# A change to a kernel

A Trainium2 kernel in raw Bass. Each change is traced through the code before it is run; then its result is given, and at the end why.

## The inputs

From the reference program:

~~~python
D_MODEL = 1024
BATCH = 1
SEQ = 512
DEPTH = 1
EPS = 1e-6
CONV_WIDTH = 4
N_BRANCHES = 3
GMLP_WIDTH = D_MODEL
GMLP_GROUPS = 8
GMLP_GROUP_DIM = GMLP_WIDTH // GMLP_GROUPS
GMLP_CHUNK = 128
LRU_WIDTH = D_MODEL
LRU_HEADS = 8
LRU_HEAD_DIM = LRU_WIDTH // LRU_HEADS
LRU_C = 8.0
SSD_WIDTH = D_MODEL
SSD_HEAD_DIM = 64
SSD_HEADS = SSD_WIDTH // SSD_HEAD_DIM
SSD_GROUPS = 4
SSD_HEADS_PER_GROUP = SSD_HEADS // SSD_GROUPS
SSD_STATE = 128
SSD_CHUNK = 128
SSD_CONV_DIM = SSD_WIDTH + 2 * SSD_GROUPS * SSD_STATE
MLP_HIDDEN = 4 * D_MODEL
GMLP_IN = 2 * GMLP_WIDTH
LRU_IN = 2 * LRU_WIDTH
SSD_IN = SSD_WIDTH + SSD_CONV_DIM + SSD_HEADS
GATE_IN = N_BRANCHES * D_MODEL
D_IN = GMLP_IN + LRU_IN + SSD_IN + GATE_IN
SPLIT_POINTS = (GMLP_IN,
                GMLP_IN + LRU_IN,
                GMLP_IN + LRU_IN + SSD_WIDTH,
                GMLP_IN + LRU_IN + SSD_WIDTH + SSD_CONV_DIM,
                GMLP_IN + LRU_IN + SSD_IN)
DEPTH_2 = 2
MEM_LEN = 256
D_FF = 2816
def setup_inputs(seed=0):
    out = dict(first_inputs(seed))
    for name, value in second_inputs(seed + 1).items():
        if name != "x":
            out[name + "_2"] = value
    return out
def setup_inputs(seed=0):
    import zlib
    import numpy as np
    out = dict(_drawn_inputs(seed))
    spreads = {}
    factors = {'lru_b_r': 5.982,
     'lru_b_i': 3.912,
     'ffn1_norm_2': 5.429,
     'mix_norm_2': 3.491,
     'conf_dw_b_2': 6.214,
     'conf_ln_g_2': 36.245,
     'conf_ln_b_2': 36.623,
     'xa_norm_2': 8.0,
     'mem_norm_2': 8.0,
     'ffn2_norm_2': 8.0,
     'final_norm_2': 32.283}
    for name, (base, spread) in spreads.items():
        noise = np.random.default_rng([zlib.crc32(name.encode()), seed]).standard_normal(out[name].shape)
        drawn = base * np.exp(spread * noise) if base else spread * noise
        out[name] = __import__('jax').numpy.asarray(drawn.astype(out[name].dtype))
    for name, factor in factors.items():
        out[name] = (out[name] * factor).astype(out[name].dtype)
    return out
~~~

## The kernel

This version passes the check below. Parts that the changes do not touch are left out, as marked.

~~~python
from contextlib import ExitStack
import numpy as np
import concourse.bass as bass
from concourse import mybir
P = 128
S = 512
D = 1024
KT = D // P
NB = S // P
MEM = 256
EPS = 1e-6
LN_EPS_2 = 1e-5
# ... lines 13 to 21 left out
F32 = mybir.dt.float32
# ... lines 23 to 37 left out
for _b, _items in enumerate(BATCHES):
# ... lines 39 to 48 left out
for _l in range(2):
    for _i, _n in enumerate(FFN_PARTS):
        PHASES += [(f"f1u{_l}{_i}", _n, 8), (f"f1d{_l}{_i}", 4, _n)]
    PHASES += [(f"kidx{_l}", 1, 8), (f"qidx{_l}", 1, 8), (f"conv{_l}", 5, 8), (f"q{_l}", 2, 8), (f"k{_l}", 2, 8), (f"vv{_l}", 2, 8),
               (f"xk{_l}", 4, 8), (f"xv{_l}", 4, 8),
               (f"mwo{_l}", 4, 8), (f"xq{_l}", 4, 8), (f"xo{_l}", 4, 8)]
    for _i, _n in enumerate(FFN_PARTS):
        PHASES += [(f"f2u{_l}{_i}", _n, 8), (f"f2d{_l}{_i}", 4, _n)]
P0, NPAIR, KTS = {}, {}, {}
_at = 0
for _name, _n, _k in PHASES:
    P0[_name], NPAIR[_name], KTS[_name] = _at, _n, _k
# ... lines 61 to 63 left out
INDEX = 68
ONE_PANEL = [P0[f"kidx{_l}"] for _l in range(2)]
BY_TOKEN = [P0[f"{_n}{_l}"] + _i for _n in ("vv", "xv") for _l in range(2) for _i in range(NPAIR[f"{_n}{_l}"])]
BANK = {}
# ... lines 68 to 106 left out
class Signal:
    marks = {}
    def __init__(self, sem, name):
        self.sem, self.name, self.n = sem, name, 0
    def mark(self, *key):
        self.n += 1
        Signal.marks[self.name, key] = self.n
        return 1
    def at(self, *key):
        return Signal.marks.get((self.name, key), 1)
HALF = S // 2
# ... lines 118 to 126 left out
def build_program(nc, A, out):
    names = [n for n, _, _ in PHASES]
    last_pair = TOTAL - 1
    with ExitStack() as ctx:
        def sb(name, shape, dt=F32):
            return ctx.enter_context(nc.sbuf_tensor(name, shape, dt))
        def sem(name):
            return ctx.enter_context(nc.semaphore(name))
        def signal(name):
            return Signal(sem(name), name)
        raw = sb("raw", [P, 2, KT, 256])
        w_hi = sb("w_hi", [P, 2, KT, P], F32R)
        w_lo = sb("w_lo", [P, 2, KT, P], F32R)
        xn_hi = sb("xn_hi", [P, KT * S], F32R)
        xn_lo = sb("xn_lo", [P, KT * S], F32R)
        y_hi = sb("y_hi", [P, KT * S], F32R)
# ... lines 143 to 153 stand in the diff
        stat = sb("stat", [P, S])
        rstd = sb("rstd", [P, S])
        small = sb("small", [P, 256])
        size = 37 * S + 8
        arena_at = (nc.sbuf_base + 31) // 32 * 32
        arena = sb("arena", [P, size])
# ... lines 160 to 171 left out
        def at(off, *shape):
            n = int(np.prod(shape))
            assert off + n <= size, (off, shape, size)
            v = arena[:, off:off + n]
            if len(shape) == 1:
                return v
            dims = "abcd"[:len(shape)]
            return v.rearrange(f"p ({' '.join(dims)}) -> p {' '.join(dims)}", **dict(zip(dims[:-1], shape[:-1])))
# ... lines 180 to 184 left out
        B = [ctx.enter_context(nc.psum_tensor(f"B{i}", [P, S], F32)) for i in range(4)] + G
        s_load = [sem("s_load0"), sem("s_load1")]
        s_whi, s_wlo = sem("s_weights_hi"), sem("s_weights_lo")
        s_mm, s_free = sem("s_panels_multiplied"), sem("s_pairs_evacuated")
# ... lines 189 to 194 left out
        full = signal("s_bank_full")
        norm_a, norm_v = signal("s_norm_act"), signal("s_norm_vector")
        sum_hi_a, sum_lo_v = signal("s_summands_hi"), signal("s_summands_lo")
        turn_a, turn_v = signal("s_turned_out_act"), signal("s_turned_out_vector")
        gmlp_v, gmlp_a, gmlp_p = signal("s_gmlp_vector"), signal("s_gmlp_act"), signal("s_gmlp_pool")
        lru_v, lru_a = signal("s_lru_vector"), signal("s_lru_act")
        xbc_v, xbc_a = signal("s_xbc_vector"), signal("s_xbc_act")
        ssd_v, ssd_a = signal("s_ssd_vector"), signal("s_ssd_act")
# ... lines 203 to 209 stand in the diff
        values_a, values_v = signal("s_memory_values_hi"), signal("s_memory_values_lo")
        xa_v, xa_a = signal("s_cross_vector"), signal("s_cross_act")
        s_dve, s_act = sem("s_vector_chain"), sem("s_act_chain")
        s_row, s_rows_out = [sem(f"s_head_row{i}") for i in range(2)], sem("s_rows_out")
        loads_free = signal("s_loads_free")
        block_p = signal("s_block_product")
        sum_v, op_a, op_v = signal("s_weight_block_sum"), signal("s_weight_block_hi"), signal("s_weight_block_lo")
        seed_a, gone_v = signal("s_bank_seeded"), signal("s_block_evacuated")
        square_a = signal("s_fp32_square")
        mix_v, mix_a, mix_lo_v = signal("s_token_mix"), signal("s_token_mix_hi"), signal("s_token_mix_lo")
        T = S
# ... lines 221 to 240 left out
        acs = rstd
# ... lines 242 to 256 left out
        sincos = at(4 * T, 2, T)
# ... lines 258 to 262 left out
        qi = arena[:, 14 * T:16 * T]
        ki = arena[:, 16 * T:17 * T]
        kw = arena[0:INDEX, 21 * T:22 * T]
        twofold = arena[0:64, 18 * T:18 * T + 2 * P].rearrange("p (a b) -> p a b", a=2)
# ... lines 267 to 273 stand in the diff
        cv = [at((35 + k) * T, T) for k in range(2)]
        score, work = at(29 * T, T), at(30 * T, T)
        relus = [at(31 * T, T), at(32 * T, T)]
        bias = [qcausal, tmp(0, 2 * P), at(26 * T + 64, 3 * P), work]
        p_tiles, pt_tiles = [at(x * T, T) for x in (31, 28, 29)], [at(x * T, T) for x in (32, 27)]
        o_tok = rstd
        p_sums, p_inverse = small[:, 16:32], small[:, 32:48]
        sincos_r = at(33 * T, 2, T)
# ... lines 282 to 287 left out
        def source(name, i):
# ... lines 289 to 305 left out
            if name[:2] == "ga" or name == "gb":
                return two(w_in, i * P + (F_GATE + "abc".index(name[1]) * D), A["w_branch_" + name[1]][0], i * P)
# ... lines 308 to 319 left out
            if name[0] == "f":
                layer, part = int(name[3]), int(name[4])
                k0 = sum(FFN_PARTS[:part]) * P
# ... lines 323 to 327 left out
            if n == "kidx":
# ... lines 329 to 331 left out
            first = {"conv": 0, "q": 1280, "k": 1792, "vv": 2304, "qidx": 2816}
# ... lines 333 to 339 left out
        steps = [(b, hh) for b in range(NB) for hh in range(HEADS2)]
        MIX = ("kidx", "qidx", "conv", "q", "k", "vv")
        first_panel = {x: 2 * (P0[x + "0"] - P0["kidx0"]) for x in MIX}
        rotations = {3: [("ki", 0)], 4: [("qi", 0), ("qi", 1)]}
# ... lines 344 to 356 stand in the diff
        def raw_part(n, k):
            part = raw[:, n % 2, 4 * k:4 * k + 4, :] if n in BY_TOKEN else raw[:, n % 2, :, k * P:(k + 1) * P]
            return part.rearrange("p a b -> p (a b)") if n in BY_TOKEN else part
        def weights_part(w, n, k):
# ... lines 361 to 373 left out
        adds = {x: a for a, x in enumerate(x for x in products if x[1])}
# ... lines 375 to 386 left out
        def inner_of(name):
            return (xn_hi, xn_lo) if side_of(name) else (y_hi, y_lo)
        def norm_buffers(r):
            return (y_hi, y_lo) if 6 <= r <= 10 else (xn_hi, xn_lo)
# ... lines 391 to 396 stand in the diff
            return G[2 * (P0[f"xo{l}"] % 2) + k]
        def kv_bank(l, k):
            return G[2 * (P0[f"xk{l}"] % 2) + k]
        def query_finished(i):
# ... lines 401 to 431 left out
        def accumulators(name, i):
            late = (P0[name] - 1) % 2
            x, extra = (B[BANK.get((key, name, i), 0)] for key in ("blocks", "extra"))
# ... lines 435 to 455 left out
        def ssd_pe(pe, take, turn, panel_of_gb):
            rows_in, rest_in = (0,), (1, 2, 3, 6, 7, 0)
            def row(hh):
                g, r = hh // 4, hh % 4
                bank = take(("row", g, r), (ssd_v, ("seg", g, r)), rows_in)
                pe.matmul(bank[:, :], ident[0:16, hh:hh + 1].to_broadcast([16, P]), acs[0:16, :],
                          start=True, stop=True).then_inc(full.sem, full.mark("row", g, r))
            row(0)
            for g in range(4):
# ... lines 465 to 470 left out
                bank = take(("cb", g), (ssd_v, ("cb", g)), rest_in)
# ... lines 472 to 478 left out
                for o in range(2):
                    bank = take(("st", g, o), (ssd_v, ("st", g, o)), rest_in)
# ... lines 481 to 484 left out
                for r in range(4):
                    if r % 2 == 0:
                        bank = take(("y", g, r // 2), (ssd_v, ("y", g, r // 2)), rest_in)
# ... lines 488 to 495 left out
                    if r % 2:
                        if r == 1:
                            pe.wait_ge(ssd_v.sem, ssd_v.at("st", g, 1))
                        carried = take(("carried", g, r // 2), (ssd_v, ("carried", g, r // 2)),
# ... lines 500 to 504 left out
        def dsa_pe(pe, l, take, turn, half_kv, rotate, part_of_mixed):
            other = 4 + 2 * (1 - P0[f"xk{l}"] % 2)
            score_in, turned_in, sums_in, out_in = (2, 3, other + 1), (other,), (0,), ((1,), (0,))
            def scores(s):
                b, hh = steps[s]
                w = (b + 1) * P
                if b == 0:
                    pe.wait_ge(rope_v.sem, rope_v.at("tile", l, "k", hh // 2))
                pair_banks = [take(("s", l, s + x), (dsa_v, ("s", l, s + x)), score_in) for x in range(2)]
# ... lines 514 to 518 left out
            def sums(step):
                bank = take(("cln", l, step), (conv_v, ("stat", l, step)), sums_in)
# ... lines 521 to 526 left out
            for i in range(-3, len(steps)):
# ... lines 528 to 537 left out
                if i >= 0:
# ... lines 539 to 541 left out
                    if hh == 0:
                        obank = take(("o", l, b), (dsa_v, ("o", l, b)), out_in[b % 2])
                    pe.wait_ge(dsa_a.sem, dsa_a.at("pt", l, i))
# ... lines 545 to 550 left out
                if 0 <= i + 1 < len(steps):
                    pe.wait_ge(dsa_a.sem, dsa_a.at("exp", l, i + 1))
                    turn(("p", l, i + 1), [att_p(i + 1)[:, t * P:(t + 1) * P] for t in range(steps[i + 1][0] + 1)],
                         (dsa_a, ("pt", l, i + 1)), turned_in)
# ... lines 555 to 560 left out
        def cross_pe(pe, l, take, turn, half_query, part_of_output):
# ... lines 562 to 606 left out
        def _(pe):
# ... lines 608 to 616 left out
            def take(key, until, among=None):
                if among:
                    b = among[banks.get(among, 0) % len(among)]
                    banks[among] = banks.get(among, 0) + 1
                else:
                    b = banks["next"] % banks["count"]
                    banks["next"] += 1
                if banks["until"][b] is not None:
                    s_, k_ = banks["until"][b]
                    pe.wait_ge(s_.sem, s_.at(*k_))
                banks["until"][b] = until
                BANK[key] = b
                return B[b]
# ... lines 630 to 633 left out
            def turn(key, blocks, until, among=None):
# ... lines 635 to 638 left out
                m.then_inc(full.sem, full.mark(*key))
# ... lines 640 to 729 left out
            def by_tile(sig, key, panel_=0):
                def ready(k, kt):
                    if k == panel_:
                        pe.wait_ge(sig.sem, sig.at(*key, kt))
# ... lines 734 to 786 left out
            def mix(groups):
                pe.wait_ge(gmlp_v.sem, gmlp_v.at("normed", NB - 1))
                for g in groups:
                    bank = take(("mix", g), (gmlp_v, ("mixed", g)))
# ... lines 791 to 795 left out
            def lru_gates(jj):
# ... lines 797 to 799 left out
                for g in range(2):
                    bank = take(("ri", jj, g), (lru_a, ("ri", jj, g)))
# ... lines 802 to 812 left out
            def memory_values(l, i, k, n, half):
# ... lines 814 to 820 left out
                for kt in (4 * k + 2 * half, 4 * k + 2 * half + 1):
                    w = slice(kt % 4 * 256, kt % 4 * 256 + 256)
                    for t in range(2):
                        x = slice(kt * S + t * P, kt * S + (t + 1) * P)
                        for o, (a, c) in enumerate(((hi, w_hi), (hi, w_lo), (lo, w_hi))):
# ... lines 826 to 829 left out
            def half_kv(l, x):
# ... lines 831 to 843 left out
                for kt in range(4 * (x % 2), 4 * (x % 2) + 4):
                    if x < 2:
                        pe.wait_ge(norm_v.sem, norm_v.at("mem_lo", l, kt))
                    for t, (a, b) in enumerate(((w_hi, hi), (w_hi, lo), (w_lo, hi))):
# ... lines 848 to 851 left out
            def half_query(l, x):
                i, k, n = x // 4, x % 4 // 2, P0[f"xq{l}"] + x // 4
                if x % 2 == 0:
                    if i == 0:
                        take(("query", l, k), (xa_v, ("q", l, 0)), (2 + k,))
# ... lines 857 to 864 left out
                for kt in range(4 * (x % 2), 4 * (x % 2) + 4):
                    if x < 2:
                        pe.wait_ge(norm_v.sem, norm_v.at("lo", 6 + 5 * l, kt))
                    for t, (a, b) in enumerate(((w_hi, hi), (w_hi, lo), (w_lo, hi))):
# ... lines 869 to 872 left out
            def part_of_mixed(l, k, tiles):
# ... lines 874 to 881 left out
                for kt in tiles:
                    if kt < 2:
                        pe.wait_ge(conv_v.sem, conv_v.at("lo", l, kt))
                    for t, (a, b) in enumerate(((w_hi, hi), (w_hi, lo), (w_lo, hi))):
# ... lines 886 to 889 left out
            def part_of_output(l, k, tiles):
# ... lines 891 to 898 left out
                for kt in tiles:
                    pe.wait_ge(xa_v.sem, xa_v.at("lo", l, kt))
                    for t, (a, b) in enumerate(((w_hi, hi), (w_hi, lo), (w_lo, hi))):
# ... lines 902 to 917 left out
            ssd_pe(pe, take, turn, panel_of_gb)
            wide(False)
            def group_sums(g):
                bank = take(("zsum", g), (z_v, ("var", g)))
# ... lines 922 to 933 left out
            def both_sums(i, k):
                if (i, k) == (0, 0):
                    norm_pe(2)
                    bank = take(("norm", 4), (norm_v, ("var", 4)))
# ... lines 938 to 947 left out
            def out_first_half(i, k):
                if (i, k) == (2, 1):
                    pe.wait_ge(norm_a.sem, norm_a.at("gained", 3))
                    for t in range(NB):
# ... lines 952 to 968 stand in the diff
                for i in range(2):
                    n = P0[f"vv{l}"] + i
                    pe.wait_ge(s_free, n - 1)
                    for k in range(2):
                        pe.wait_ge(s_wlo, 2 * n + k + 1)
                        for b in range(NB):
                            bank = G[2 * (n % 2) + b // 2][:, 256 * (b % 2):256 * (b % 2) + 256]
                            for kt in range(4 * k, 4 * k + 4):
                                x = slice(kt * S + b * P, kt * S + (b + 1) * P)
                                w = slice(kt % 4 * 256, kt % 4 * 256 + 256)
                                for t, (a, c) in enumerate(((hi, w_hi), (hi, w_lo), (lo, w_hi))):
# ... lines 980 to 984 left out
            def between_panels(l, p):
                if p == 0:
                    norm_pe(5 + 5 * l)
                if p == 3:
                    pe.wait_ge(s_free, P0[f"kidx{l}"] + 1)
                    turn(("w_tok", l), [kw[:, t * P:(t + 1) * P] for t in range(NB)], (rope_v, ("w_tok", l)))
                    bank = take(("rstd_tok", l), (rope_v, ("rstd_tok", l)))
                    pe.wait_ge(rope_v.sem, rope_v.at("rstd", l))
                    for t in range(NB):
                        m = pe.matmul(bank[:, t:t + 1], rstd[:, t * P:(t + 1) * P], ident[:, 0:1], start=True, stop=True)
                    m.then_inc(full.sem, full.mark("rstd_tok", l))
                for key in rotations.get(p, ()):
                    rotate(l, key)
                if p in index_heads:
                    b, heads = index_heads[p]
                    w = (b + 1) * P
                    pe.wait_ge(rope_v.sem, rope_v.at("tile", l, "qi", 1))
                    for i in heads:
                        o = 64 * (i % 2)
                        bank = take(("idx", l, b, i), (dsa_a, ("idx", l, b, i)))
                        pe.matmul(bank[:, 0:w], cut(qi, i // 2)[o:o + 64, b * P:(b + 1) * P], ki[o:o + 64, 0:w],
                                  start=True, stop=True).then_inc(full.sem, full.mark("idx", l, b, i))
            for l in range(2):
                def ffn(f, r):
                    for part in range(3):
                        first, last = (f, l, part) == ("f1", 0, 0), (f, l, part) == ("f2", 1, 2)
                        gemm(f"{f}u{l}{part}", normed_for(f"{f}u{l}{part}"), ready=None if part else by_tile(norm_v, ("lo", 2 if first else r)),
                             after=memory if (f, l, part) == ("f1", 0, 1) else None if part else both_sums if first else sums_after_first(r),
                             unroll=(f, l, part) == ("f1", 0, 1))
                        if part < 2:
                            blocks(f"{f}d{l}{part}")
                            continue
                        gemm(f"{f}d{l}{part}", inner_of(f"{f}d{l}{part}"), ready=y_ready(BASE[f"{f}d{l}{part}"][2], FFN_PARTS[part]),
# ... lines 1018 to 1022 left out
                n = P0[f"kidx{l}"]
                hi, lo = normed_for(f"kidx{l}")
                pe.wait_ge(s_free, n - 1)
                pe.wait_ge(s_wlo, 2 * n + 2)
                for kt in range(KT):
                    pe.wait_ge(norm_v.sem, norm_v.at("lo", r + 1, kt))
                    for t, (a, b) in enumerate(((key_hi, hi), (key_hi, lo), (key_lo, hi))):
# ... lines 1030 to 1036 left out
                dsa_pe(pe, l, take, turn, half_kv, rotate, part_of_mixed)
# ... lines 1038 to 1046 left out
                cross_pe(pe, l, take, turn, half_query, part_of_output)
# ... lines 1048 to 1052 left out
            bank = take(("norm", 14), (norm_v, ("var", 14)))
# ... lines 1054 to 1064 left out
        def ssd_act(act, link, after_panel_of_gb):
            for g in range(4):
# ... lines 1067 to 1071 left out
                def exponentials(r):
# ... lines 1073 to 1078 left out
                    part = slice(64 * (r % 2), 64 * (r % 2) + 64)
                    act.activation(head_exp[r // 2][part, :], row_of(g, r)[part, :], ACT.Exp)\
# ... lines 1081 to 1092 left out
        def sum_hi(act, what, value, *key):
            act.activation(parts_of_sum(what)[0], value, ACT.Copy).then_inc(sum_hi_a.sem, sum_hi_a.mark(what, *key))
# ... lines 1095 to 1114 left out
        def dsa_act(act, l, prep, product):
# ... lines 1116 to 1133 left out
            for i in range(-2, len(steps)):
                s, p = i + 2, kv_finished(i)
                if s < len(steps):
# ... lines 1137 to 1139 left out
                    act.activation(att_p(s)[:, 0:w], att_p(s)[:, 0:w], ACT.Exp, scale=-1.0, bias=small[:, s % 4:s % 4 + 1],
                                   accum_out=p_sums[:, c:c + 1]).then_inc(dsa_a.sem, dsa_a.mark("exp", l, s))
# ... lines 1142 to 1150 left out
                if 0 <= s < len(steps):
# ... lines 1152 to 1155 left out
                    act.activation(att_pt(s)[:, 0:w], B[BANK.get(("p", l, s), 0)][:, 0:w], ACT.Copy)\
                       .then_inc(dsa_a.sem, dsa_a.mark("pt", l, s))
# ... lines 1158 to 1222 left out
        def _(act):
# ... lines 1224 to 1372 left out
            def seed(name, i, which):
# ... lines 1374 to 1379 left out
                dst, value = {"y": (y, x), "z": (z, x), "w": (w, z)}[which]
# ... lines 1381 to 1456 left out
            act.dma_start(consts[:, :], A["consts"]).then_inc(s_const, 16)
# ... lines 1458 to 1465 left out
            act.wait_ge(norm_v.sem, norm_v.at("rstd", 0))
# ... lines 1467 to 1695 left out
            def sines(i):
                if i in (2, 4):
                    c = i // 2 - 1
                    act.wait_ge(trig_v.sem, trig_v.at("angle", c))
                    act.activation(sincos[:, c, :], ang[2 + c], ACT.Sin).then_inc(trig_a.sem, trig_a.mark(c))
            for l in range(2):
                def ffn(f, r):
                    for part in range(3):
                        swiglu(f"{f}u{l}{part}", None if part else r, {1: memory, 2: sines}.get(part) if (f, l) == ("f1", 0) else None)
                        if part < 2:
                            blocks(f"{f}d{l}{part}")
                        elif (f, l) == ("f1", 0) or f == "f1":
                            follow(f"{f}d{l}{part}", r + 1, "mix_norm_2", 8 * l)
                        elif l == 0:
                            follow(f"{f}d{l}{part}", 9, "ffn1_norm_2", 8)
                        else:
                            follow(f"{f}d{l}{part}", 14, more_of=gained)
# ... lines 1713 to 1715 left out
                for p, (name, i, k) in enumerate(mix):
                    n = P0[f"{name}{l}"] + i
                    prep(n, n % 2, LANDED[n + 1], k)
                    if p == 0:
                        for x, m in enumerate((ident, rot)):
                            for o in range(2):
                                ins = act.activation(twofold[:, x, 64 * o:64 * o + 64], m[0:64, 0:64], ACT.Copy)
                        ins.then_inc(dsa_a.sem, dsa_a.mark("twofold", l))
# ... lines 1724 to 1726 left out
                        act.wait_ge(conv_v.sem, conv_v.at("gate", l, k))
                        act.activation(tmp(4 + k), tmp(4 + k), ACT.Sigmoid).then_inc(conv_a.sem, conv_a.mark("gate", l, k))
                    if name in ("qidx", "q", "k"):
                        if k == 0:
# ... lines 1731 to 1739 stand in the diff
                    if name == "vv" and k == 1:
# ... lines 1741 to 1746 stand in the diff
                                                 ACT.Copy, scale=rstd_tok[:, b:b + 1])
                        ins.then_inc(s_free, 1)
                    if p in index_heads:
                        b, heads = index_heads[p]
                        w = (b + 1) * P
                        for x in heads:
# ... lines 1753 to 1755 left out
                            act.activation(relus[x % 2][:, 0:w], B[BANK.get(("idx", l, b, x), 0)][:, 0:w], ACT.Relu,
                                           scale=IDX_SCALE).then_inc(dsa_a.sem, dsa_a.mark("idx", l, b, x))
# ... lines 1758 to 1772 left out
            act.wait_ge(norm_v.sem, norm_v.at("rstd", 14))
# ... lines 1774 to 1777 left out
        def ssd_dve(dve, link, after_panel_of_gb):
            dve.wait_ge(xbc_v.sem, xbc_v.at("conv", 15))
            dve.wait_ge(ssd_a.sem, ssd_a.at("sst"))
            def by_head(part, g, k):
                h0 = part + 4 * g + 2 * k
                return sst[:, :, h0:h0 + 2][:, :, :, None].to_broadcast([P, NB, 2, 64])
            def differences(g, r):
                hh = 4 * g + r
                before = ((hh - 2) // 4, (hh - 2) % 4)
                d = head_decay[r % 2]
                dve.wait_ge(ssd_a.sem, ssd_a.at("row", g, r))
                if hh >= 2:
                    dve.wait_ge(ssd_v.sem, ssd_v.at("m", *before))
# ... lines 1791 to 1802 left out
            for g in range(4):
# ... lines 1804 to 1815 left out
                dve.tensor_tensor(cb[:, :, :], B[BANK.get(("cb", g), 0)][:, :].rearrange("p (c l) -> p c l", c=NB),
                                  causal[:, None, :].to_broadcast([P, NB, P]), ALU.mult)\
# ... lines 1818 to 1841 left out
        def sum_lo(dve, lo_of, what, value, *key):
            hi, lo = parts_of_sum(what)
            dve.wait_ge(sum_hi_a.sem, sum_hi_a.at(what, *key))
            lo_of(lo, value, hi).then_inc(sum_lo_v.sem, sum_lo_v.mark(what, *key))
        def skip(dve, g, k):
# ... lines 1847 to 1851 left out
            dve.wait_ge(ssd_a.sem, ssd_a.at("row", g, 2 * k + 1))
            if 2 * g + k:
                dve.wait_ge(ssd_v.sem, ssd_v.at("out", (2 * g + k - 1) // 2, (k + 1) % 2))
            dve.tensor_tensor(head_carried[:, P:S], B[BANK.get(("carried", g, k), 0)][:, P:S], e[:, P:S], ALU.mult)\
# ... lines 1856 to 1867 stand in the diff
        def index_scores(dve, link, l, b, heads):
            w = (b + 1) * P
            for i in heads:
                dve.wait_ge(dsa_a.sem, dsa_a.at("idx", l, b, i))
# ... lines 1872 to 1878 left out
            if heads[-1] == IDXH - 1:
                diagonal = score[:, b * P:(b + 1) * P]
                link(dve.tensor_tensor(diagonal, diagonal, qcausal, ALU.add))
# ... lines 1882 to 1895 left out
        def dsa_dve(dve, link, l, lo_of, prep_lo):
# ... lines 1897 to 1919 left out
            def out_tok(b):
                c = 8 * (b % 2)
                dve.wait_ge(full.sem, full.at("o", l, b, HEADS2 - 1))
                dve.wait_ge(dsa_a.sem, dsa_a.at("exp", l, 8 * b + HEADS2 - 1))
# ... lines 1924 to 1937 left out
            for i in range(-3, len(steps)):
# ... lines 1939 to 1952 left out
                if i in last_selection:
                    select(dve, link, 3, (last_selection[i],))
# ... lines 1955 to 2013 left out
        def _(dve):
# ... lines 2015 to 2089 left out
            def mix_value(name, p, kind_, values, even, odd):
# ... lines 2091 to 2095 left out
                else:
                    before, o = (D12, o2) if kind_ == D12O else (D12O, o1)
                    dve.wait_ge(mix_v.sem, mix_v.at(name, p, before))
# ... lines 2099 to 2103 left out
            def blocks(name, scale):
                def evacuate(i, bank, panel_, tokens, sign, after):
                    dst = cut(h, 2 * i + panel_)[:, tokens * HALF:(tokens + 1) * HALF]
# ... lines 2107 to 2300 left out
            def swiglu(name, r=None, more=None):
                def body(i, n, q, landed):
# ... lines 2303 to 2309 left out
                    if last:
# ... lines 2311 to 2316 left out
                        dve.tensor_tensor(tmp(q), G[2 * q][:, :], rstd[:, :], ALU.mult).then_inc(s_ao, 1)
                        first_operands(down, 1)
                        product(n, 1)
                        dve.tensor_tensor(tmp(4 + q), G[2 * q + 1][:, :], rstd[:, :], ALU.mult).then_inc(s_free, 1)
# ... lines 2321 to 2343 left out
                    dve.tensor_tensor(tmp(q), G[2 * q][:, :], rstd[:, :], ALU.mult).then_inc(s_ao, 1)
# ... lines 2345 to 2347 left out
                    dve.tensor_tensor(tmp(4 + q), G[2 * q + 1][:, :], rstd[:, :], ALU.mult).then_inc(s_free, 1)
# ... lines 2349 to 2429 left out
            dve.reciprocal(x_rstd, x_sums).then_inc(norm_v.sem, norm_v.mark("rstd", 0))
            dve.wait_ge(norm_v.sem, norm_v.at("rstd", 0))
# ... lines 2432 to 2662 left out
            def group_norm(g):
                for k in range(2):
                    j = 2 * g + k
                    dve.scalar_tensor_tensor(tmp(4 + k), cut(xbc, j), col("ssd_norm_g", j), rstd[:, :], ALU.mult, ALU.mult)\
# ... lines 2667 to 2744 left out
            def angles(i):
                if i == 0:
                    dve.wait_ge(s_pos, 16)
                    link(dve.tensor_copy(ang[0], ang[4].bitcast(I32)))
                    link(dve.tensor_scalar(ang[1], ang[0], inv_freq, None, ALU.mult))
                c = (i - 1) // 2
                if i in (1, 3):
                    link(dve.tensor_scalar(ang[0], ang[1], 1.0 / (2 * np.pi), 0.25 * (1 - c), ALU.mult, ALU.add))
                    link(dve.tensor_scalar(ang[0], ang[0], ROUND, ROUND, ALU.add, ALU.subtract))
                    link(dve.scalar_tensor_tensor(ang[2 + c], ang[0], -TURN[0], ang[1], ALU.mult, ALU.add))
                if i in (2, 4):
                    for part in TURN[1:]:
                        link(dve.scalar_tensor_tensor(ang[2 + c], ang[0], -part, ang[2 + c], ALU.mult, ALU.add))
                    link(dve.tensor_scalar(ang[2 + c], ang[2 + c], (1 - c) * np.pi / 2, PI, ALU.add, ALU.min))
                    dve.tensor_scalar(ang[2 + c], ang[2 + c], -PI, None, ALU.max).then_inc(trig_v.sem, trig_v.mark("angle", c))
            for l in range(2):
                def ffn(f, r):
                    for part in range(3):
                        swiglu(f"{f}u{l}{part}", None if part else r, {1: memory, 2: angles}.get(part) if (f, l) == ("f1", 0) else None)
                        if (f, l, part) == ("f1", 0, 0):
                            dve.wait_ge(norm_v.sem, norm_v.at("xn", 2, KT - 1))
                        if part < 2:
                            blocks(f"{f}d{l}{part}", 0.5)
                        elif f == "f1":
                            follow(f"{f}d{l}{part}", 0.5, r + 1, "mix_norm_2", 8 * l)
                        elif l == 0:
                            follow(f"{f}d{l}{part}", 0.5, 9, "ffn1_norm_2", 8)
                        else:
                            follow(f"{f}d{l}{part}", 0.5, 14)
# ... lines 2774 to 2780 left out
                for p, (name, i, k) in enumerate(mix):
# ... lines 2782 to 2785 left out
                    if p == 1:
                        product(n, k)
                        dve.wait_ge(s_free, n)
                        dve.tensor_copy(kw, bank[0:INDEX, :]).then_inc(s_free, 1)
                        dve.wait_ge(s_free, n + 1)
                        norm_var(r + 1)
# ... lines 2792 to 2799 stand in the diff
                            dve.wait_ge(s_free, n)
                        product(n, k)
                        dst = (av[k][:, 30:30 + S], tmp(4 + k), bg[k], hc[k][:, 2:2 + S], tmp(2 + k))[i]
                        ins = dve.tensor_tensor(dst, bank, rstd[:, :], ALU.mult)
# ... lines 2804 to 2817 left out
                    if p == 3:
                        dve.wait_ge(full.sem, full.at("rstd_tok", l))
                        dve.tensor_copy(rstd_tok, B[BANK.get(("rstd_tok", l), 0)][:, 0:NB])\
                           .then_inc(rope_v.sem, rope_v.mark("rstd_tok", l))
                        dve.wait_ge(rope_v.sem, rope_v.at("rstd_tok", l))
                        dve.wait_ge(full.sem, full.at("w_tok", l))
                        dve.tensor_tensor(w_tok[:, :, :],
                                          B[BANK.get(("w_tok", l), 0)][:, :].rearrange("p (t h) -> p t h", t=NB)[:, :, 64:INDEX],
                                          rstd_tok[:, :, None].to_broadcast([P, NB, 4]), ALU.mult)\
                           .then_inc(rope_v.sem, rope_v.mark("w_tok", l))
                        dve.wait_ge(rope_v.sem, rope_v.at("w_tok", l))
# ... lines 2829 to 2838 stand in the diff
                def values_lo(j):
                    if 2 <= j < 6:
                        dve.wait_ge(values_a.sem, values_a.at(l, j - 2))
                        lo_of(cut(xv_lo, j - 2), cut(xv_flat, j - 2), cut(xv_hi, j - 2))\
                            .then_inc(values_v.sem, values_v.mark(l, j - 2))
                follow(f"mwo{l}", 1.0, r + 2, "xa_norm_2", 8 * l, values_lo)
                def query(l, x, k):
# ... lines 2846 to 2849 left out
                    ins = dve.tensor_tensor(cut(xq, 2 * x + k), (query_bank(l, k) if x else B[2 + k])[:, :], rstd[:, :], ALU.mult)
# ... lines 2851 to 2868 left out
            dve.reciprocal(x_rstd, x_sums).then_inc(norm_v.sem, norm_v.mark("rstd", 14))
            dve.wait_ge(norm_v.sem, norm_v.at("rstd", 14))
# ... lines 2871 to 2879 left out
        def _(pool):
# ... lines 2881 to 2884 left out
            for dst, src in ((g_bc, A["gmlp_ln_g"]), (b_bc, A["gmlp_ln_b"]),
                             (bs_bc, A["gmlp_b_s"].rearrange("o g t -> o (g t)"))):
                pool.dma_start(dst, src.to_broadcast([P, D])).then_inc(s_gb, 16)
            pool.wait_ge(gmlp_v.sem, gmlp_v.at("y", 3))
            for g, w in enumerate(("lru_w_r", "lru_w_i")):
# ... lines 2890 to 2903 left out
            for l in range(2):
                for (kind_, t, k), a in adds.items():
# ... lines 2906 to 2909 left out
                    for x in range(2):
                        part = slice(x * S // 2, (x + 1) * S // 2)
                        ins = pool.tensor_tensor(acc[:, part], acc[:, part], tap_buffers[a % 4][:, part], ALU.add)
# ... lines 2913 to 2918 left out
def constants():
    i = np.arange(P)
    ident = np.eye(P, dtype=np.float32)
    causal = (i[None, :] >= i[:, None]).astype(np.float32)
# ... lines 2923 to 2934 stand in the diff
         "w_mlp_up", "w_mlp_down", "final_norm_g", "mem_2", "positions_2", "ffn1_norm_2", "ffn1_w_gate_2",
         "ffn1_w_up_2", "ffn1_w_down_2", "mix_norm_2", "w_in_2", "conf_dw_2", "conf_dw_b_2", "conf_ln_g_2",
         "conf_ln_b_2", "sc_dw_2", "w_out_2", "xa_norm_2", "mem_norm_2", "xa_wq_2", "xa_wkv_2", "xa_wo_2",
         "ffn2_norm_2", "ffn2_w_gate_2", "ffn2_w_up_2", "ffn2_w_down_2", "final_norm_2"]
def kernel(**inputs):
    import concourse.bacc as bacc
    import concourse.bass_utils as bass_utils
    arrays = {f"in_{n}": np.ascontiguousarray(inputs[n]) for n in NAMES}
    arrays["in_consts"] = constants()
    def build():
        nc = bacc.Bacc("TRN2", target_bir_lowering=False, num_devices=1)
        A = {n[3:]: nc.dram_tensor(n, a.shape, mybir.dt.from_np(a.dtype), kind="ExternalInput").ap()
             for n, a in arrays.items()}
# ... lines 2948 to 2954 left out
~~~

## The check

Each version is built for the chip and then run in the instruction-level simulator with its race detector on. The run must end, and the outputs must be finite and agree with the reference within bounds. A version can fail by a data race, a semaphore race, a deadlock, NaN or inf, wrong values, a read of memory that it has not written, or a refusal by the build. The simulator fills memory that was never written with NaN and refuses most reads of bytes that still belong to an earlier tile.

## Change 1, to the kernel above

~~~diff
--- before.py
+++ after.py
@@ -143,11 +143,11 @@
         y_lo = sb("y_lo", [P, KT * S], F32R)
         n_hi, n_lo, b_hi, b_lo = y_hi, y_lo, xn_hi, xn_lo
         h = sb("h", [P, KT * S])
-        consts = sb("consts", [P, 4 * P + 1])
+        consts = sb("consts", [P, 4 * P + 2])
         ones_r = sb("ones_r", [P, P], F32R)
         ident, causal, rot, qcausal = (consts[:, i * P:(i + 1) * P] for i in range(4))
         ones = ones_r[:, :].bitcast(F32)
-        inv_freq = consts[:, 4 * P:4 * P + 1]
+        inv_freq, swap_sign = consts[:, 4 * P:4 * P + 1], consts[:, 4 * P + 1:4 * P + 2]
         par = sb("par", [P, 4 * P])
         temps_at = (nc.sbuf_base + 31) // 32 * 32
         temps = sb("temps", [P, 6 * S])
@@ -203,7 +203,8 @@
         z_v, z_a = signal("s_z_vector"), signal("s_z_act")
         split_a, split_v = signal("s_split_hi"), signal("s_split_lo")
         trig_v, trig_a = signal("s_angles"), signal("s_sines")
-        rope_v = signal("s_rope")
+        rope_v, rope_a = signal("s_rope"), signal("s_rope_tile_evacuated")
+        s_swap = [sem("s_even_tile_swapped"), sem("s_odd_tile_swapped")]
         conv_v, conv_a, conv_p = signal("s_conv_vector"), signal("s_conv_act"), signal("s_conv_pool")
         dsa_v, dsa_a = signal("s_dsa_vector"), signal("s_dsa_act")
         kv_a = signal("s_memory_keys_act")
@@ -267,7 +268,8 @@
         v_key = [at(x * T, 512) for x in (18, 19, 20, 21)]
         w_tok = small[:, 128:144].rearrange("p (t h) -> p t h", h=4)
         rstd_tok = small[:, 240:244]
-        rope_part = at(17 * T, T)
+        rope_parts = [at(19 * T, T), at(17 * T, T)]
+        key_rope_part = at(20 * T, T)
         av = [at(22 * T + k * (S + 30), S + 30) for k in range(2)]
         hc = [at(24 * T + 60 + k * (S + 2), S + 2) for k in range(2)]
         bg = [at((27 + k) * T, T) for k in range(2)]
@@ -344,13 +346,13 @@
         rotations |= {first_panel["q"] + 2 + t: [("q", t)] for t in range(4)} | {first_panel["k"] + 2 + t: [("k", t)] for t in range(4)}
         index_heads = {p + i: (b, (2 * i, 2 * i + 1)) for b, p in ((1, 5), (2, 10), (3, 16)) for i in range(2)}
         selections = {p: (1, range(*r)) for p, r in {6: (0, 1), 7: (1, 3), 8: (3, 7), 9: (7, 11), 10: (11, 15), 11: (15, 16)}.items()}
-        selections |= {p: (2, range(*r)) for p, r in {12: (0, 3), 13: (3, 4), 14: (4, 7), 15: (7, 10)}.items()}
-        selections |= {p: (2, range(2 * p - 26, 2 * p - 24)) for p in range(18, 21)}
-        selections |= {p: (3, range(*r)) for p, r in {21: (0, 1), 22: (1, 2), 23: (2, 3), 24: (3, 5), 25: (5, 7)}.items()}
+        selections |= {p: (2, range(*r)) for p, r in {12: (0, 4), 13: (4, 6), 14: (6, 7), 15: (7, 9)}.items()}
+        selections |= {p: (2, range(p - 9, p - 8)) for p in range(18, 25)}
+        selections |= {25: (3, range(0, 2))}
         mean_step, square_step, root_step = 20, 23, 25
         short_step = 2
         kv_pause = (19, 20)
-        last_selection = {i: n for n, i in enumerate((1, 5, 7, 9, 11, 13, 15, 17, 19), 7)}
+        last_selection = {i: n for n, i in enumerate((-2, 0, 1, 3, 4, 5, 7, 8, 9, 11, 13, 15, 17, 19), 2)}
         PARTS_OF_SUM = {"norm": (0, 1), "both": (2, 3)}
         def parts_of_sum(what):
             return [temps_r[:, x * S:(x + 1) * S] for x in PARTS_OF_SUM[what]]
@@ -391,6 +393,10 @@
         def rope_tile(key):
             kind_, t = key
             return {"q": lambda: cut(qkv, t), "k": lambda: cut(qkv, 4 + t), "qi": lambda: cut(qi, t), "ki": lambda: ki}[kind_]()
+        swaps = [(l, key) for l in range(2) for key in [("qi", 0), ("qi", 1)] + [(x, t) for x in "qk" for t in range(4)]]
+        def swapped(l, key):
+            parity = key[1] % 2
+            return s_swap[parity], 64 * (1 + [x for x in swaps if x[1][1] % 2 == parity].index((l, key)))
         cross_steps = [(x, b) for x in range(4) for b in range(NB)]
         head_at = {3: 0, 9: 1, 12: 2, 15: 3}
         def query_bank(l, k):
@@ -952,17 +958,15 @@
                         turn(("out", t, 0), [cut(h_gained, j)[:, t * P:(t + 1) * P] for j in range(4)], (turn_a, ("out", t, 0)))
             def rotate(l, key, among=None):
                 kind_, t = key
+                if kind_ != "ki":
+                    return
                 pe.wait_ge(s_free, P0[{"qi": "qidx", "ki": "kidx"}.get(kind_, kind_) + str(l)] + t // 2 + 1)
                 bank = take(("rot", l) + key, (rope_v, ("rot", l) + key), among)
-                if kind_ == "ki":
-                    twice = take(("twice", l), (rope_v, ("tile", l, "ki", 0)))
-                    pe.wait_ge(dsa_a.sem, dsa_a.at("twofold", l))
-                    pe.wait_ge(s_free, P0[f"kidx{l}"] + 1)
-                    pe.matmul(bank[:, :], twofold[:, 1, :], kw[0:64, :], start=True, stop=True)
-                    pe.matmul(twice[:, :], twofold[:, 0, :], kw[0:64, :], start=True, stop=True)\
-                      .then_inc(full.sem, full.mark("rot", l, *key))
-                    return
-                pe.matmul(bank[:, :], rot, rope_tile(key), start=True, stop=True)\
+                twice = take(("twice", l), (rope_v, ("tile", l, "ki", 0)))
+                pe.wait_ge(dsa_a.sem, dsa_a.at("twofold", l))
+                pe.wait_ge(s_free, P0[f"kidx{l}"] + 1)
+                pe.matmul(bank[:, :], twofold[:, 1, :], kw[0:64, :], start=True, stop=True)
+                pe.matmul(twice[:, :], twofold[:, 0, :], kw[0:64, :], start=True, stop=True)\
                   .then_inc(full.sem, full.mark("rot", l, *key))
             def values(l):
                 hi, lo = normed_for(f"vv{l}")
@@ -1731,9 +1735,19 @@
                             act.wait_ge(s_free, n)
                         product(n, k)
                         dst = cut(qi if name == "qidx" else qkv, 2 * i + k + (4 if name == "k" else 0))
+                        key = ({"qidx": "qi"}.get(name, name), 2 * i + k)
                         ins = act.activation(dst, G[2 * (n % 2) + k][:, :], ACT.Copy)
                         if k == 1:
                             ins.then_inc(s_free, 1)
+                            act.wait_ge(s_free, n + 1)
+                        else:
+                            ins.then_inc(rope_a.sem, rope_a.mark(l, *key))
+                            act.wait_ge(rope_a.sem, rope_a.at(l, *key))
+                        before = swaps.index((l, key))
+                        if key[0] != "qi":
+                            act.wait_ge(rope_v.sem, rope_v.at("tile", l, *swaps[before - 2][1]))
+                        for o in range(0, P, 32):
+                            act.dma_start(rope_parts[k][o:o + 32, :], dst[o + 32 - o % 64 * 2:o + 64 - o % 64 * 2, :]).then_inc(s_swap[k], 16)
                     if p < 4:
                         for j in (2 * p, 2 * p + 1):
                             mem_hi(act, l, j)
@@ -1741,6 +1755,8 @@
                         act.wait_ge(s_free, n)
                         product(n, k)
                         act.wait_ge(rope_v.sem, rope_v.at("rstd_tok", l))
+                        if i == 0:
+                            act.wait_ge(rope_v.sem, rope_v.at("tile", l, "k", 2))
                         for b in range(NB):
                             ins = act.activation(v_key[b][:, i * 256:(i + 1) * 256],
                                                  G[2 * (n % 2) + b // 2][:, 256 * (b % 2):256 * (b % 2) + 256],
@@ -1856,12 +1872,15 @@
                .then_inc(ssd_v.sem, ssd_v.mark("carried", g, k))
             dve.wait_ge(ssd_v.sem, ssd_v.at("carried", g, k))
             dve.tensor_tensor(x[:, P:S], x[:, P:S], head_carried[:, P:S], ALU.add).then_inc(ssd_v.sem, ssd_v.mark("out", g, k))
-        def rope(dve, link, l, key, part):
-            x = rope_tile(key)
-            dve.wait_ge(full.sem, full.at("rot", l, *key))
-            dve.tensor_tensor(part, B[BANK.get(("rot", l) + key, 0)][:, :], sincos_r[:, 1, :], ALU.mult)\
-               .then_inc(rope_v.sem, rope_v.mark("rot", l, *key))
-            plain = B[BANK.get(("twice", l), 0)][:, :] if key[0] == "ki" else x
+        def rope(dve, link, l, key):
+            x, part = rope_tile(key), key_rope_part if key[0] == "ki" else rope_parts[key[1] % 2]
+            if key[0] == "ki":
+                dve.wait_ge(full.sem, full.at("rot", l, *key))
+                plain, other = B[BANK.get(("twice", l), 0)][:, :], B[BANK.get(("rot", l) + key, 0)][:, :]
+            else:
+                dve.wait_ge(*swapped(l, key))
+                plain, other = x, part
+            dve.tensor_tensor(part, other, sincos_r[:, 1, :], ALU.mult).then_inc(rope_v.sem, rope_v.mark("rot", l, *key))
             link(dve.tensor_tensor(x, plain, sincos_r[:, 0, :], ALU.mult))
             dve.tensor_tensor(x, x, part, ALU.add).then_inc(rope_v.sem, rope_v.mark("tile", l, *key))
             dve.wait_ge(rope_v.sem, rope_v.at("tile", l, *key))
@@ -2792,8 +2811,8 @@
                         dve.wait_ge(norm_a.sem, norm_a.at("std", r + 1))
                         dve.reciprocal(rstd[:, :], stat[:, :]).then_inc(rope_v.sem, rope_v.mark("rstd", l))
                         dve.wait_ge(rope_v.sem, rope_v.at("rstd", l))
-                        for c in range(2):
-                            ins = dve.tensor_tensor(sincos_r[:, c, :], sincos[:, c, :], rstd[:, :], ALU.mult)
+                        dve.scalar_tensor_tensor(sincos_r[:, 1, :], sincos[:, 1, :], swap_sign, rstd[:, :], ALU.mult, ALU.mult)
+                        ins = dve.tensor_tensor(sincos_r[:, 0, :], sincos[:, 0, :], rstd[:, :], ALU.mult)
                         link(ins)
                     if name == "conv":
                         if k == 0:
@@ -2829,10 +2848,10 @@
                     if p < 4:
                         for j in (2 * p, 2 * p + 1):
                             mem_lo(dve, l, j)
+                    for key in rotations.get(p, ()):
+                        rope(dve, link, l, key)
                     if p in index_heads:
                         index_scores(dve, link, l, *index_heads[p])
-                    for key in rotations.get(p, ()):
-                        rope(dve, link, l, key, rope_part)
                     if p in selections:
                         select(dve, link, *selections[p])
                 dsa_dve(dve, link, l, lo_of, prep_lo)
@@ -2923,12 +2942,13 @@
     rot = np.zeros((P, P), np.float32)
     for m in range(P):
         if m % 64 < 32:
-            rot[m + 32, m] = -1.0
+            rot[m + 32, m] = 1.0
         else:
             rot[m - 32, m] = 1.0
     qcausal = np.where(i[None, :] <= i[:, None], 0.0, NEG).astype(np.float32)
     freq = np.float32(10000.0) ** (-np.arange(0, 64, 2, dtype=np.float32) / np.float32(64))
-    return np.concatenate([ident, causal, rot, qcausal, np.tile(freq, 4)[:, None].astype(np.float32)], axis=1)
+    return np.concatenate([ident, causal, rot, qcausal, np.tile(freq, 4)[:, None].astype(np.float32),
+                           np.where(i % 64 < 32, -1.0, 1.0)[:, None].astype(np.float32)], axis=1)
 NAMES = ["x", "norm_mix_g", "w_in", "b_gate", "gmlp_ln_g", "gmlp_ln_b", "gmlp_w_s", "gmlp_b_s", "lru_conv_w", "lru_conv_b",
          "lru_w_r", "lru_b_r", "lru_w_i", "lru_b_i", "lru_lambda", "ssd_conv_w", "ssd_conv_b", "ssd_dt_bias",
          "ssd_a_log", "ssd_d", "ssd_norm_g", "w_branch_a", "w_branch_b", "w_branch_c", "w_out", "norm_mlp_g",
~~~

### Trace

**1. The diff, hunk by hunk.**
- `consts` gains one column, `swap_sign`.
- New signal `rope_a` and two semaphores `s_swap[0..1]`.
- `rope_part` (17T) becomes `rope_parts` at 19T and 17T, plus `key_rope_part` at 20T.
- `selections` and `last_selection` are re-cut.
- `swaps` and `swapped` compute wait values.
- PE `rotate` keeps only `ki`.
- ACT issues four DMAs per q/k/qi tile, with new waits; `vv` gains a wait on tile `("k", 2)`.
- DVE `rope` takes its second operand from the DMA result.
- `sincos_r[:, 1]` is multiplied by `swap_sign`.
- On DVE, `rope` moves ahead of `index_scores`.
- `rot` loses its minus sign; the constants array gains a column.

**2. Space.** Printed tensors in bytes per partition: raw 16384, w_hi and w_lo 16384, xn and y 65536, h 16384, consts 2056, ones_r 512, par 2048, temps 12288, stat and rstd 4096, small 1024, arena (37·512+8)·4 = 75808. The sum is 212520. The SBUF page gives about 208 KiB, about 212,800, so about 300 remain on the printed lines. Growth is 4 bytes, and none if slots are padded to 32 (2052 and 2056 both round to 2080). Other allocations may be in left-out lines; no refusal follows.

**3. Constants and signs.** The concatenation is 4·128+1+1 = 514 columns, matching `[P, 4 * P + 2]`. For `ki`, `twofold[:, 1, :]` copies `rot[0:64, 0:64]`, so output m is row m%64+32 for m%64<32 and row m%64−32 otherwise, all positive. The minus now sits in `swap_sign`, −1 for i%64<32. Product with sine gives −x[m+32]·sin and +x[m−32]·sin, the old result.

**4. DMA indices.** Does `dst[o + 32 - o % 64 * 2 : ...]` select the partner half? o=0 gives 32:64; o=32 gives 0:32; o=64 gives 96:128; o=96 gives 64:96. All are in range and match the permutation. Each transfer is 32 partitions by 512 fp32, with partitions in dim 0.

**5. DMA source ready?** For k=0 the ACTIVATE increments `rope_a` and ACT waits for that mark. For k=1 it increments `s_free` and ACT waits for `n + 1`; only one increment per pair takes it there, and pair n's is this one. So the write has completed before the DMA reads it; issue order is not relied on.

**6. The swap semaphore.** Could a wait be met by other increments? Four DMAs of +16 make 64. Even-parity order per layer is qi0, q0, q2, k0, k2, with waits 64, 128, 192, 256, 320; layer 1 continues from 384 to 640. The DMA page warns about in-flight DMAs sharing a semaphore. The four of one group are awaited by their full total, so partial counts cannot pass. The next group of the parity is issued after `rope_v.at("tile", l, *swaps[before - 2][1])`: index 2 (q0) waits for qi0, 4 (q2) for q0, 6 (k0) for q2, 8 (k2) for k0. That tile's DVE work follows its own wait on the semaphore. For qi in layer 1 there is no explicit wait. The even tile is covered by ACT's wait for `("k", 2)` at `vv`; k3 of layer 0 is followed by all later DVE work on which ACT's subsequent products depend. Two increments groups cannot mix.

**7. Buffer lifetimes.** `rope_parts[0]` at 19T and `key_rope_part` at 20T lie on `v_key[1]` and `v_key[2]`. First `v_key` write is in vv0, k=1, panel 23. The added `if i == 0` wait demands tile k2, the last even user; the ki use at panel 3 precedes it on DVE. k3's rope at panel 23 uses 17T, outside `v_key` (18T to 22T). `twofold` (18T) and `kw` (21T) do not overlap 19T or 20T. In the other direction, DVE overwrites x only after the full swap count, so the DMA has finished reading x. Whether something unseen lives at 19T or 20T in panels 0 to 22 is in left-out lines.

**8. Deadlock through the new ACT waits.** Panels: kidx 0–1, qidx 2–3, conv 4–13, q 14–17, k 18–21, vv 22–25. ACT in panel 16 (q2) waits for tile q0, roped by DVE in panel 16. Panel 16 also has index heads of block 3: DVE `index_scores` waits for ACT's Relu, which ACT issues after its rope wait. In the old DVE order this would be a cycle. The hunk puts `for key in rotations.get(p, ())` before `index_scores`, so DVE ropes q0 first (its swap came in panel 14), then ACT proceeds to the Relus. Panel 17 is the same with q1. Panel 18: k0 waits for q2, roped in DVE panel 18, swap from panel 16. Panel 21: k3 waits for k1, DVE panel 21, swap from 19. Panel 23: ACT waits for k2, DVE panel 22. ACT's `prep` for a panel precedes these waits, so DVE's low half is not blocked by them. No cycle on the printed lines.

**9. Removed PE work.** The q, k and qi rotations took a bank and waited on `s_free`. PE consumers keep waits: `scores` waits for tile `k, hh // 2`, and DVE ropes q tiles (panels 16–19) before k tiles (20–23), so the q tile is covered; index products wait for `("qi", 1)`. Remaining `take` calls carry their own `until`. Calls to `rotate` from `between_panels` return early for these keys. `rope` calls with the old five-argument form appear in no printed line; all rotations end by panel 23, so a later call has no key.

**10. Selections.** Block 2: 0–3, 4–5, 6, 7–8, then one each at panels 18 to 24, 9 to 15: sixteen, in order. Block 3: 0 and 1 in panel 25, then fourteen entries numbered 2 to 15 with distinct i from −2 to 19, all within `range(-3, ...)`. The final i is 19 as before. Does `score` survive? Block 3's scores finish in panel 17; step 0 now reads them in panel 25 rather than 21. The printed writers of 29T are `index_scores` and `p_tiles[2]`, the latter in the attention after panel 25. Block 2 now has nine steps, not ten, before panel 16 overwrites `score`. Block 1 already ran steps 11–15 after block 2's score writes began, which suggests later steps do not read `score`; the body of `select` is left out.

**11. DVE operands.** `scalar_tensor_tensor` takes two SBUF tensors and a `[P, 1]` fp32 scalar, all starting at partition 0, so the quadrant hazard does not arise. `swap_sign` arrives with the same `consts` DMA as `inv_freq` and `qcausal`, used earlier by DVE. The cosine multiply comes last and carries `link`; the engine's queue is strict FIFO, so the sine multiply is finished too. For `ki`, each multiply has one PSUM input. In `rope`, `part` is complete before the add because `link` follows a later multiply.

**12. Weighing.** No fault is established. The riskiest new access is the DMA write into `rope_parts[k]` against DVE's reading of the previous tile there; it is closed by `act.wait_ge(rope_v.sem, rope_v.at("tile", l, *swaps[before - 2][1]))`. What remains is unseen residents of 19T and 20T and the body of `select`. The forecast is a pass.

Verdict before the run: it passes the check (chance of passing: 84 in 100).

### Result

The version passed the check. It also gave the right result on a Trainium2 chip.

## Why change 1 passed

A near version failed with a data race:

~~~text
RaceCondition: Single-core race (core 0)
WRITE(arena) without proper synchronization with prior op WRITE(arena) that updates s_even_tile_swapped to 16, but this WRITE only waited on s_even_tile_swapped >= 0. The prior op is SDMA packets on HWDGE queue of Activation (qActDynamicHW) engines 0,1,2,3,4,5,6,7,8,9,10,11,12,13,14,15 (#3 on engine 0).
Prior Instruction I-21512 : ACT DMACopy wait:S[s_rope_tile_evacuated]>=1 out=[dt.float32@arena_set+9728:[[18952, 32], [1, 512]]] in=[dt.float32@arena_set+613632:[[18952, 32], [1, 512]]] queue=qActDynamicHW mode=Copy oob_is_err=True cce_op=AluOpType.bypass single_packet=False ant_dge_precooked=False  update:S[s_even_tile_swapped]+=16
[cut]
~~~

From that version to this one:

~~~diff
--- before.py
+++ after.py
@@ -270,4 +270,5 @@
         rstd_tok = small[:, 240:244]
         rope_parts = [at(19 * T, T), at(17 * T, T)]
+        key_rope_part = at(20 * T, T)
         av = [at(22 * T + k * (S + 30), S + 30) for k in range(2)]
         hc = [at(24 * T + 60 + k * (S + 2), S + 2) for k in range(2)]
@@ -1873,5 +1874,5 @@
             dve.tensor_tensor(x[:, P:S], x[:, P:S], head_carried[:, P:S], ALU.add).then_inc(ssd_v.sem, ssd_v.mark("out", g, k))
         def rope(dve, link, l, key):
-            x, part = rope_tile(key), rope_parts[key[1] % 2]
+            x, part = rope_tile(key), key_rope_part if key[0] == "ki" else rope_parts[key[1] % 2]
             if key[0] == "ki":
                 dve.wait_ge(full.sem, full.at("rot", l, *key))
@@ -2848,8 +2849,8 @@
                         for j in (2 * p, 2 * p + 1):
                             mem_lo(dve, l, j)
+                    for key in rotations.get(p, ()):
+                        rope(dve, link, l, key)
                     if p in index_heads:
                         index_scores(dve, link, l, *index_heads[p])
-                    for key in rotations.get(p, ()):
-                        rope(dve, link, l, key)
                     if p in selections:
                         select(dve, link, *selections[p])
~~~

The place most likely to break is the first use of `rope_parts[0]` in a layer. In panel 2 ACT starts the four `qi` tile 0 DMAs into 19T. The guard `if key[0] != "qi":` exempts them from the `rope_v` wait on DVE's earlier use of that buffer. In panel 3 DVE ropes `ki`, and `swapped` is consulted only in the `else` branch, so `ki` waits on `full` alone. DVE first waits for `qi` tile 0's swap in panel 4. The two writers are therefore unordered and must not share bytes.

`key_rope_part = at(20 * T, T)`, chosen for `key[0] == "ki"`, keeps them apart. The near version used `rope_parts[key[1] % 2]`, which for `ki` is 19T. Its message agrees. The output offset 9728 is 19·512. The input offset 613632 is 32·18952 + 14·512, which is `qi` tile 0 from partition 32. The ACT wait `s_rope_tile_evacuated>=1` marks the first such tile. The cut message does not name the other WRITE, with `s_even_tile_swapped >= 0`. DVE's `ki` multiply is the printed write of 19T that comes before any wait on that semaphore, and the first two hunks move only that write. The third hunk matters only in panels 16 and 17, where both calls occur; it removes the cycle of step 8, not this race.

The deciding rule comes from the DMA page and the message: the data has landed only at the full semaphore count, so a compute access to those bytes that is not ordered before the DMA's issue usually needs a wait for that count, its own or one of another engine that it follows. In the kernel before the change only DVE wrote `rope_part`. The chip run was right as well.

The trace in hindsight. The forecast was right. No step that the pass rests on is false; in step 11 "used earlier by DVE" holds for `inv_freq`, while the first printed DVE use of `qcausal`, in `index_scores`, comes after that of `swap_sign`. Steps 6 and 7 carried the pass: full counts of 64 per tile, and the `("k", 2)` wait before `v_key` is written. The main gap is the `ki` multiply against the unguarded `qi` tile 0 DMA. Step 7 checked 20T against `v_key`, `twofold` and `kw`, but not why `ki` needs a buffer apart from 19T, and step 12 named the `before - 2` wait, which `qi` tiles skip. Step 2's 212520 and step 8's panels recount correctly. Steps 2, 7, 10 and 11 leaned on left-out allocations, unseen users of 19T and 20T, and the bodies of `select` and `link`; the pass settles these for the simulator, and the chip run gave the right result.

To carry over. When a DMA issued by another engine takes over a scratch buffer that one engine used to write alone, list every remaining writer of those bytes, and check the first tiles that a guard such as `if key[0] != "qi":` exempts.
